# A change to a kernel

A Trainium2 kernel in Tile. Each change is traced through the code before it is run; then its result is given, and at the end why.

## The inputs

From the reference program:

~~~python
D_MODEL = 1024
BATCH = 1
SEQ = 1024
DEPTH = 1
CHUNK = 64
N_BRANCH = 4
BRANCH_W = D_MODEL // N_BRANCH
RMS_EPS = 1e-6
NEG_BIG = -1e30
LOG_FLOOR = 1e-30
HG_HEADS = 4
HG_DK = 128
HG_DV = BRANCH_W // HG_HEADS
POOL_WINDOWS = (2, 4, 8, 16)
POOL_GROUP = BRANCH_W // len(POOL_WINDOWS)
SA_HEADS = 4
SA_DH = BRANCH_W // SA_HEADS
IDX_HEADS = 8
IDX_DH = 64
TOPK_MAX = 256
Q_BLOCK = 128
N_MEM = 256
MEM_HEADS = 4
MEM_DH = BRANCH_W // MEM_HEADS
D_FF = -(-8 * D_MODEL // (3 * 256)) * 256
SPLIT_SIZES = (HG_HEADS * HG_DK, HG_HEADS * HG_DK, BRANCH_W, BRANCH_W,
               BRANCH_W,
               SA_HEADS * SA_DH, SA_DH, SA_DH,
               IDX_HEADS * IDX_DH, IDX_DH, IDX_HEADS,
               MEM_HEADS * MEM_DH)
N_IN = sum(SPLIT_SIZES)
kernel_name = "hybrid_hgrn2_pool_dsa_memxattn_block"
F32 = jnp.float32
_drawn_inputs = setup_inputs
def setup_inputs(seed: int = 0) -> dict:
    key = jax.random.key(seed)
    ks = jax.random.split(key, 18)
    L, D = DEPTH, D_MODEL
    nrm = lambda k, shape, fan: jax.random.normal(k, shape, F32) * (fan ** -0.5)
    gain = lambda k, shape: 1.0 + 0.1 * jax.random.normal(k, shape, F32)
    return {
        "x": jax.random.normal(ks[0], (BATCH, SEQ, D), F32),
        "mem": jax.random.normal(ks[1], (BATCH, N_MEM, D), F32),
        "lb_logits": jax.random.normal(ks[2], (L, HG_HEADS * HG_DK), F32),
        "w_in": nrm(ks[3], (L, D, N_IN), D),
        "w_gate": nrm(ks[4], (L, N_BRANCH, D, D), D),
        "w_branch": nrm(ks[5], (L, N_BRANCH, BRANCH_W, D), BRANCH_W),
        "w_out": nrm(ks[6], (L, D, D), D),
        "hgrn_norm": gain(ks[7], (L, BRANCH_W)),
        "pool_w": nrm(ks[8], (L, len(POOL_WINDOWS), POOL_GROUP, POOL_GROUP), POOL_GROUP),
        "pool_scale": gain(ks[9], (L, BRANCH_W)),
        "w_mem_kv": nrm(ks[10], (L, D, 2 * MEM_HEADS * MEM_DH), D),
        "norm_mem": gain(ks[11], (L, D)),
        "norm_mix_pre": gain(ks[12], (L, D)),
        "norm_mix_post": gain(ks[13], (L, D)),
        "norm_ffn_pre": gain(ks[14], (L, D)),
        "norm_ffn_post": gain(ks[15], (L, D)),
        "w_ffn_gate_up": nrm(ks[16], (L, D, 2 * D_FF), D),
        "w_ffn_down": nrm(ks[17], (L, D_FF, D), D_FF),
    }
def setup_inputs(seed=0):
    import zlib
    import numpy as np
    out = dict(_drawn_inputs(seed))
    spreads = {}
    factors = {'norm_mem': 4.606, 'hgrn_norm': 3.432, 'pool_scale': 2.802}
    for name, (base, spread) in spreads.items():
        noise = np.random.default_rng([zlib.crc32(name.encode()), seed]).standard_normal(out[name].shape)
        drawn = base * np.exp(spread * noise) if base else spread * noise
        out[name] = __import__('jax').numpy.asarray(drawn.astype(out[name].dtype))
    for name, factor in factors.items():
        out[name] = (out[name] * factor).astype(out[name].dtype)
    return out
~~~

## The kernel

This version passes the check below. Parts that the changes do not touch are left out, as marked.

~~~python
from contextlib import ExitStack
import numpy as np
import concourse.bass as bass
import concourse.tile as tile
from concourse import mybir
from concourse.masks import make_identity
from concourse._compat import with_exitstack
F32 = mybir.dt.float32
F32R = mybir.dt.float32r
U8 = mybir.dt.uint8
AF = mybir.ActivationFunctionType
OP = mybir.AluOpType
AX = mybir.AxisListType
D = 1024
T = 1024
HT = 512
NK = D // 128
CH = 64
N_IN = 3016
D_FF = 2816
EPS = 1e-6
NEG = -1e30
POOL_K = ()
DROPPED = -3e38
C_HQ, C_HF, C_HI, C_HG, C_PZ = 0, 512, 1024, 1280, 1536
C_SQ, C_SK, C_SV, C_IQ, C_IK, C_IW, C_MQ = 1792, 2048, 2112, 2176, 2688, 2752, 2760
BR_A, BR_B, BR_C, BR_M = 0, 1, 2, 3
@with_exitstack
def tile_hybrid_block(ctx, tc, x, x_t, mem_t, cols, w_in, w_gate, w_branch, w_out, hgrn_norm,
                      pool_w, w_mem_kv, norm_mix_post, norm_ffn_pre, norm_ffn_post,
                      w_ffn_gate_up, w_ffn_down, out, dbg=None):
    nc = tc.nc
    x, out = x[0], out[0]
    w_in, w_gate, w_branch, w_out = w_in[0], w_gate[0], w_branch[0], w_out[0]
    w_mem_kv, w_fgu, w_fd = w_mem_kv[0], w_ffn_gate_up[0], w_ffn_down[0]
    sb = ctx.enter_context(tc.tile_pool(name="sb", bufs=1))
    ps = ctx.enter_context(tc.tile_pool(name="ps", bufs=1, space=bass.MemoryType.PSUM))
    dr = ctx.enter_context(tc.tile_pool(name="dr", bufs=1, space=bass.MemoryType.DRAM))
    CLASSES = {"b16": 5, "b8": 4, "b4": 6, "t2": 3, "pj": 2}
    def st(shape, dt=F32, name=None, bufs=1, tag=None):
        return sb.tile(shape, dt, name=name, tag=tag or name, bufs=CLASSES.get(tag, bufs))
    PSUM_BUFS = {"A": 4, "B": 2, "C": 2}
    def pt(tag):
        return ps.tile([128, 512], F32, name="ps" + tag, tag="ps" + tag, bufs=PSUM_BUFS[tag])
    def f32(ap):
        return ap.bitcast(F32)
    dma = nc.sync.dma_start
    def debug(name, ap):
        if dbg is not None and name in dbg:
            dma(dbg[name], ap)
    ident = st([128, 128], name="ident")
    ones = st([128, 128], name="ones")
    mhalf = st([128, 8], name="mhalf")
    def bcast_row(src, n):
        return bass.AP(tensor=src.tensor, offset=src.offset, ap=[[0, 128], [1, n]])
    masks = st([128, 6, 32], U8, name="masks")
    def build_masks():
        for l in range(6):
            m = st([128, 128], name="mtmp", tag="t2")
            if l < 5:
                h = 1 << l
                nb = 64 // h
                nc.gpsimd.memset(m, 1.0)
                v = m.rearrange("p (n w) -> p n w", w=2 * h)
                nc.gpsimd.affine_select(out=v, in_=v, pattern=[[-2 * h, nb], [0, 2 * h]], compare_op=OP.is_ge,
                                        fill=0.0, base=0, channel_multiplier=1)
                nc.gpsimd.affine_select(out=v, in_=v, pattern=[[2 * h, nb], [0, 2 * h]], compare_op=OP.is_ge,
                                        fill=0.0, base=h - 1, channel_multiplier=-1)
                nc.gpsimd.memset(v[:, :, 0:h], 0.0)
            else:
                m = ident
            for r in range(4):
                rs = slice(32 * r, 32 * r + 32)
                nc.vector.tensor_copy(masks[rs, l, :], m[rs, rs])
    biasc = st([128, 256], name="biasc")
    invc = st([128, 2, 16], name="invc")
    def build_consts():
        nc.gpsimd.memset(biasc, 0.0)
        nc.gpsimd.memset(biasc[0:64, 192:256], NEG)
        for g in range(4):
            w = 2 << g
            r0 = 64 * (g % 2)
            nc.gpsimd.memset(invc[r0:r0 + 64, g // 2, :], 1.0 / w)
            for t in range(w - 1):
                nc.gpsimd.memset(invc[r0:r0 + 64, g // 2, t:t + 1], 1.0 / (t + 1))
        for z in (hstate, zhalo, att, att32):
            nc.gpsimd.memset(z, 0.0)
    rrow = st([128, HT], name="rrow")
    rcol = st([128, 8], name="rcol")
    colt = st([128, 22], name="colt")
    g_mem, g_pre, pscale, lb_in = colt[:, 0:8], colt[:, 8:16], colt[:, 16:18], colt[:, 18:22]
    hgain = st([128, 256], name="hgain")
    lbt = st([128, 4, 2], name="lbt")
    poolw = st([128, 2, 2, 128], F32R, name="poolw")
    def load_small():
        dma(hgain, bcast_row(hgrn_norm, 256))
        lg = st([128, 8], name="lg")
        nc.vector.tensor_tensor(lg[:, 4:8], lb_in, lb_in, op=OP.subtract)
        nc.scalar.activation(lg[:, 0:4], lg[:, 4:8], AF.Exp)
        rc = st([128, 4], name="lrc")
        nc.vector.reciprocal(rc, lg[:, 0:4])
        nc.vector.tensor_tensor(lg[:, 4:8], lg[:, 0:4], rc, op=OP.mult)
        nc.vector.tensor_tensor(lbt[:, :, 0], lg[:, 4:8], lg[:, 4:8], op=OP.subtract)
        nc.vector.tensor_scalar(lbt[:, :, 1], lbt[:, :, 0], -1.0, 1.0, op0=OP.mult, op1=OP.add)
        pw = st([128, 256], name="pw", tag="t2")
        nc.gpsimd.memset(pw, 0.0)
        for g in range(4):
            r0 = 64 * (g % 2)
            c0 = (g // 2) * 128 + r0
            dma(pw[r0:r0 + 64, c0:c0 + 64], pool_w[0, g])
        hi = poolw[:, 0].rearrange("p a b -> p (a b)")
        lo = poolw[:, 1].rearrange("p a b -> p (a b)")
        nc.scalar.activation(hi, pw, AF.Copy)
        nc.gpsimd.tensor_tensor(lo, pw, f32(hi), op=OP.subtract)
    h1d = [dr.tile([128, D], F32, name=f"h1d{i}", tag=f"h1d{i}") for i in range(8)]
    skd = st([128, 2, T], F32R, name="skd", tag="b8")
    ikh = dr.tile([128, 2, HT], F32, name="ikh", tag="ikh")
    mkd = dr.tile([128, 2, 2, 256], F32, name="mkd", tag="mkd")
    vgd = dr.tile([128, 2, 4, 256], F32, name="vgd", tag="vgd")
    svt = st([128, 8, 64], name="svt")
    iwt = st([128, 8, 8], name="iwt")
    mvt = st([128, 2, 256], name="mvt")
    hstate = st([128, 4, 64], name="hstate")
    zhead = st([128, 16], name="zhead")
    zhalo = st([128, 2, 16], name="zhalo")
    att = st([128, 4, 128], name="att")
    att32 = st([128, 4, 32], name="att32")
    def copy(o, i):
        nc.scalar.activation(o, i, AF.Copy)
    def split_ps(p, hi, lo):
        nc.scalar.activation(hi, p, AF.Copy)
        nc.vector.tensor_tensor(lo, p, f32(hi), op=OP.subtract)
    def times_rstd(o, p):
        nc.vector.tensor_tensor(o, p, rrow, op=OP.mult)
    def twice_silu(o, t, p, scale=0.5):
        nc.scalar.activation(t, p, AF.Tanh, scale=scale)
        nc.vector.scalar_tensor_tensor(o, t, 1.0, p, op0=OP.add, op1=OP.mult)
    def pow_half(ms, w=1):
        r = st([128, 8], name="rstd", bufs=6)
        nc.gpsimd.tensor_tensor(r[:, 0:w], ms, mhalf[:, 0:w], op=OP.pow)
        return r
    def rstd_of(ss, n, w=1):
        ms = st([128, 8], name="ms", bufs=6)
        nc.vector.tensor_scalar(ms[:, 0:w], ss, 1.0 / n, EPS, op0=OP.mult, op1=OP.add)
        return pow_half(ms[:, 0:w], w)
    def mean_eps(ss):
        ms = st([128, 1], name="mse", bufs=10)
        nc.vector.tensor_scalar(ms, ss, 1.0 / D, EPS, op0=OP.mult, op1=OP.add)
        return ms
    def rstd_two(ms0, s1):
        ms = st([128, 8], name="ms", bufs=6)
        nc.vector.tensor_scalar(ms[:, 0:1], s1, 1.0 / D, ms0, op0=OP.mult, op1=OP.add)
        return pow_half(ms[:, 0:1])
    def square_sum(src, junk, name="ss"):
        ss = st([128, 1], name=name, bufs=10)
        nc.scalar.activation(junk, src, AF.Square, accum_out=ss)
        return ss
    def norm_gain(dst, src, gain, junk=None):
        ss = square_sum(src, dst if junk is None else junk)
        r = rstd_of(ss, D)
        nc.vector.scalar_tensor_tensor(dst, src, r[:, 0:1], gain, op0=OP.mult, op1=OP.mult)
    def transpose_in(xn, hi, lo, c0, tag):
        for g in range(2):
            p = pt(tag)
            pv = p.rearrange("p (a b) -> p a b", a=4)
            for a in range(4):
                k = 4 * g + a
                nc.tensor.transpose(pv[:, a, :], xn[:, k * 128:(k + 1) * 128], ident)
            split_ps(pv, hi[:, 4 * g:4 * g + 4, c0:c0 + 128], lo[:, 4 * g:4 * g + 4, c0:c0 + 128])
    side = []
    side_tag = ["A"]
    def spt():
        return pt(side_tag[0])
    def step_side():
        for e in list(side):
            for _ in range(e[1]):
                if next(e[0], "end") == "end":
                    side.remove(e)
                    break
    def start(gen, rate=1):
        e = [gen, rate]
        side.append(e)
        return e
    def need(e):
        if e in side:
            for _ in e[0]:
                pass
            side.remove(e)
    class Unit:
        def __init__(self, loads, shape, mm, evac=None, pre=None, proj=None):
            self.loads, self.shape, self.mm, self.evac = loads, shape, mm, evac
            self.pre, self.proj, self.hold, self.pieces, self.tag = pre, proj, 0, 1, None
        def load(self):
            a, b = self.shape
            raw = st([128, 1024], name="raw", bufs=3)
            self.raw = raw[:, 0:a * b].rearrange("p (a b) -> p a b", a=a)
            for c0, c1, src in self.loads:
                dma(self.raw[:, :, c0:c1], src)
        def pload(self):
            if self.proj is not None:
                self.praw = st([128, 2, 128], name="praw", bufs=3)
                dma(self.praw, self.proj)
        def split(self):
            a, b = self.shape
            hi = st([128, 1024], F32R, name="wh", bufs=3)
            lo = st([128, 1024], F32R, name="wl", bufs=3)
            self.hi = hi[:, 0:a * b].rearrange("p (a b) -> p a b", a=a)
            self.lo = lo[:, 0:a * b].rearrange("p (a b) -> p a b", a=a)
            n = a // self.pieces
            for k in range(0, a, n):
                r = slice(k, k + n)
                eng = nc.vector if k % (2 * n) else nc.gpsimd
                nc.scalar.activation(self.hi[:, r], self.raw[:, r], AF.Copy)
                eng.tensor_tensor(self.lo[:, r], self.raw[:, r], f32(self.hi[:, r]), op=OP.subtract)
        def psplit(self):
            if self.proj is not None:
                pj = st([128, 2, 2, 128], F32R, name="pjw", tag="pj")
                self.phi, self.plo = pj[:, 0], pj[:, 1]
                nc.scalar.activation(self.phi, self.praw, AF.Copy)
                nc.gpsimd.tensor_tensor(self.plo, self.praw, f32(self.phi), op=OP.subtract)
    def kview(w, k0, nk, c0, n):
        return bass.AP(tensor=w.tensor, offset=w.offset + k0 * 128 * w.shape[1] + c0,
                       ap=[[w.shape[1], 128], [128 * w.shape[1], nk], [1, n]])
    def fm_mm(u, p, xh, xl, n=HT, whi=None, wlo=None, nk=NK, n0=0):
        whi = u.hi if whi is None else whi
        wlo = u.lo if wlo is None else wlo
        ns = slice(n0, n)
        for k in range(nk):
            nc.tensor.matmul(p[:, ns], whi[:, k, :], xh[:, k, ns], start=(k == 0), stop=False)
            nc.tensor.matmul(p[:, ns], whi[:, k, :], xl[:, k, ns], start=False, stop=False)
            nc.tensor.matmul(p[:, ns], wlo[:, k, :], xh[:, k, ns], start=False, stop=(k == nk - 1))
    def fm_unit(w, cols, evac, x_of, n=HT, pre=None):
        loads, o = [], 0
        for c, wd in cols:
            loads.append((o, o + wd, kview(w, 0, NK, c, wd)))
            o += wd
        def mm(u):
            u.p = pt(u.tag or "B")
            fm_mm(u, u.p, *x_of(), n)
        return Unit(loads, (NK, 128), mm, evac and (lambda u: evac(u.p)), pre=pre)
    def by_token_halves(u0, u1, x_of):
        ev0, ev1 = u0.evac, u1.evac
        def mm0(u):
            u.p = pt("B")
        def mm1(u):
            u.p = pt("B")
            for n0 in (0, 256):
                for v in (u0, u1):
                    fm_mm(v, v.p, *x_of(), n0 + 256, n0=n0)
        u0.mm, u1.mm, u1.hold = mm0, mm1, 1
        u0.evac, u1.evac = None, lambda u: [ev0(u0), ev1(u1)]
    def tm_units(w, ktiles, k0, cols, xT_of, tags, evac, pre=None, defer=0):
        acc, res, waiting = [], [], []
        n = sum(wd for _, wd in cols)
        nu = ktiles // 2
        for ui in range(nu):
            loads, o = [], 0
            for c, wd in cols:
                loads.append((o, o + wd, kview(w, k0 + 2 * ui, 2, c, wd)))
                o += wd
            def mm(u, ui=ui):
                if ui == 0:
                    acc.extend(pt(t) for t in tags)
                xh, xl = xT_of()
                waiting.append((ui, u))
                if nu - defer <= ui < nu - 1:
                    return
                for t in range(4):
                    ts_ = slice(t * 128, (t + 1) * 128)
                    for vi, v in waiting:
                        for a in range(2):
                            k = 2 * vi + a
                            e = k == ktiles - 1
                            nc.tensor.matmul(acc[t][:, 0:n], xh[:, k, ts_], v.hi[:, a, :], start=(k == 0), stop=False)
                            nc.tensor.matmul(acc[t][:, 0:n], xh[:, k, ts_], v.lo[:, a, :], start=False, stop=False)
                            nc.tensor.matmul(acc[t][:, 0:n], xl[:, k, ts_], v.hi[:, a, :], start=False, stop=e)
                    if defer and ui == nu - 1:
                        evac(acc[t], t)
                waiting.clear()
            def end(u):
                for t in range(4):
                    evac(acc[t], t)
            u = Unit(loads, (2, n), mm, end if ui == nu - 1 and not defer else None, pre=pre if ui == 0 else None)
            u.hold = max(0, ui - (nu - defer)) if defer else 0
            res.append(u)
        return res
    prog = []
    def run():
        units = [e for e in prog if isinstance(e, Unit)]
        n = len(units)
        prog[0](lambda j: units[j].load())
        done = [0, 0]
        def advance(i):
            while done[0] < min(n, i + 3):
                units[done[0]].split()
                done[0] += 1
                if done[0] + 2 < n:
                    units[done[0] + 2].load()
            while done[1] < min(n, i + 2):
                units[done[1]].psplit()
                done[1] += 1
                if done[1] + 2 < n:
                    units[done[1] + 2].pload()
        i = 0
        for e in prog[1:]:
            if not isinstance(e, Unit):
                e()
                continue
            if e.pre is not None:
                e.pre()
            advance(i - e.hold)
            e.mm(e)
            step_side()
            if e.evac is not None:
                e.evac(e)
            i += 1
    S = {}
    def mem_load():
        S["mt"] = st([128, NK, 256], name="memx", tag="b8")
        for a in (0, 4):
            dma(S["mt"][:, a:a + 4], mem_t[a * 128:a * 128 + 512, :].rearrange("(k p) t -> p k t", p=128))
    def mem_front():
        mt = S["mt"]
        memhl = st([128, 2, NK, 256], F32R, name="memhl", tag="b16")
        mh, ml = S["memT"] = memhl[:, 0], memhl[:, 1]
        for k in range(NK):
            gain_split(mt[:, k], g_mem[:, k:k + 1], mh[:, k], ml[:, k])
        nc.scalar.activation(mt, mt, AF.Square)
        for w in (4, 2, 1):
            nc.vector.tensor_tensor(mt[:, 0:w], mt[:, 0:w], mt[:, w:2 * w], op=OP.add)
        S["mrstd"] = st([128, 256], name="mrstd", tag="t2")
        copy(S["mrstd"], rstd_rows(mt[:, 0], "C")[1][:, 0:256])
    def gain_split(x, g, hi, lo):
        nc.scalar.activation(hi, x, AF.Identity, scale=g)
        nc.vector.scalar_tensor_tensor(lo, x, g, f32(hi), op0=OP.mult, op1=OP.subtract)
    def rstd_rows(acc, tag):
        n = acc.shape[-1] // 128
        p = pt(tag)
        for t in range(n):
            nc.tensor.matmul(p[:, t:t + 1], acc[:, t * 128:(t + 1) * 128], ones[:, 0:1], start=True, stop=True)
        rs = rstd_of(p[:, 0:n], D, n)
        p = pt(tag)
        for t in range(n):
            nc.tensor.matmul(p[:, t * 128:(t + 1) * 128], rs[:, t:t + 1].to_broadcast([128, 128]), ident,
                             start=True, stop=True)
        return rs, p
    def ev_mk(c):
        def f(p):
            if c == 0:
                S["mkt"] = st([128, 2, 2, 256], F32R, name="mkt", tag="b4")
            mk = st([128, 256], name="mk", tag="t2")
            nc.vector.tensor_tensor(mk, p[:, 0:256], S["mrstd"], op=OP.mult)
            split_ps(mk, S["mkt"][:, c, 0, :], S["mkt"][:, c, 1, :])
            if c == 1:
                dma(mkd, f32(S["mkt"]))
        return f
    def ev_mv(c):
        def f(p):
            mvT = st([128, 256], name="mvT", tag="t2")
            nc.vector.tensor_tensor(mvT, p[:, 0:256], S["mrstd"], op=OP.mult)
            q = pt("C")
            for t in range(2):
                nc.tensor.transpose(q[:, t * 128:(t + 1) * 128], mvT[:, t * 128:(t + 1) * 128], ident)
            copy(mvt[:, :, c * 128:(c + 1) * 128], q[:, 0:256].rearrange("p (a b) -> p a b", a=2))
        return f
    def load_x(i):
        xt = st([128, D], name="xt", tag="b4")
        dma(xt, x[i * 128:(i + 1) * 128, :])
        return xt
    def load_xt(h, k):
        xt = st([128, 2, HT], name="xt2", tag="b4")
        dma(xt, x_t[k * 128:(k + 2) * 128, h * HT:(h + 1) * HT].rearrange("(k p) t -> p k t", p=128))
        return xt
    def uT_gen(key, h, tag_of, again=False, xts=()):
        xts = list(xts) or [load_xt(h, 0)]
        hi, lo = S[key] = (st([128, NK, HT], F32R, name="uTh", tag="b16"), st([128, NK, HT], F32R, name="uTl", tag="b16"))
        acc = None if again else st([128, HT], name="xss", tag="t2")
        for k in range(0, NK, 2):
            if len(xts) <= k // 2 + 1 < NK // 2:
                xts.append(load_xt(h, k + 2))
            xt = xts[k // 2]
            for a in range(2):
                gain_split(xt[:, a], g_pre[:, k + a:k + a + 1], hi[:, k + a], lo[:, k + a])
            if not again:
                sq = st([128, 2, HT], name="xsq", tag="b4")
                if k in POOL_K:
                    nc.gpsimd.tensor_tensor(sq, xt, xt, op=OP.mult)
                else:
                    nc.scalar.activation(sq, xt, AF.Square)
                nc.vector.tensor_tensor(sq[:, 0] if k else acc, sq[:, 0], sq[:, 1], op=OP.add)
                if k:
                    nc.vector.tensor_tensor(acc, acc, sq[:, 0], op=OP.add)
            if k % 4 == 2:
                yield
        if not again:
            rs, p = rstd_rows(acc, tag_of())
            nc.vector.tensor_copy(rcol[:, 0:4], rs[:, 0:4])
            nc.vector.tensor_scalar(rcol[:, 4:8], rs[:, 0:4], 0.5, None, op0=OP.mult)
            copy(rrow, p)
    def ikd_alloc(h):
        S["ikd"] = st([128, 2, T], F32R, name="ikd", tag="b8")
        if h == 1:
            dma(f32(S["ikd"][:, :, 0:HT]), ikh)
    def ev_skik(h):
        def f(p):
            ikd = S["ikd"]
            c = slice(h * HT, (h + 1) * HT)
            z = st([128, HT], name="zsk", tag="t2")
            times_rstd(z, p)
            copy(skd[0:64, 0, c], z[0:64])
            copy(ikd[64:128, 0, c], z[64:128])
            nc.vector.tensor_tensor(skd[0:64, 1, c], z[0:64], f32(skd[0:64, 0, c]), op=OP.subtract)
            nc.vector.tensor_tensor(ikd[64:128, 1, c], z[64:128], f32(ikd[64:128, 0, c]), op=OP.subtract)
            dma(f32(skd[64:128, :, c]), f32(skd[0:64, :, c]))
            dma(f32(ikd[0:64, :, c]), f32(ikd[64:128, :, c]))
            if h == 0:
                dma(ikh, f32(ikd[:, :, 0:HT]))
        return f
    def stack_evac(p):
        q = st([128, 2, HT], F32R, name="qst", tag="b4")
        z = st([128, HT], name="zq", tag="t2")
        lo = st([128, HT], F32R, name="qlo", tag="t2")
        times_rstd(z, p)
        copy(q[0:64, 0, :], z[0:64])
        copy(q[64:128, 1, :], z[64:128])
        nc.vector.tensor_tensor(lo[0:64], z[0:64], f32(q[0:64, 0, :]), op=OP.subtract)
        nc.vector.tensor_tensor(lo[64:128], z[64:128], f32(q[64:128, 1, :]), op=OP.subtract)
        dma(f32(q[64:128, 0, :]), f32(lo[0:64]))
        dma(f32(q[0:64, 1, :]), f32(lo[64:128]))
        return q
    def ev_iq(h, c):
        def f(p):
            if c == 0:
                score_alloc(h)
            need(S.get(("score", h, c - 2)))
            for g in S.get(("memgen", h), []) if h == 0 else []:
                need(g)
            q = stack_evac(p)
            S["score", h, c] = start(score_gen(h, c, q), 1)
        return f
    def ev_sq(h, c):
        def f(p):
            S["sq", h, c] = stack_evac(p)
        return f
    def score_alloc(h):
        if h == 0:
            t = st([128, 896], name="sc0", tag="b4")
            S["sc", 2], S["sc", 3] = t[:, 0:384], t[:, 384:896]
        else:
            S["sc", 4] = st([128, 768], name="sc4", tag="pj")[:, 0:640]
            S["sc", 5] = st([128, 768], name="sc5", tag="pj")
            t = st([128, 1920], name="sc6", tag="b8")
            S["sc", 6], S["sc", 7] = t[:, 0:896], t[:, 896:1920]
    def score_gen(h, c, q):
        ikd = S["ikd"]
        yield
        for i in ((2, 3) if h == 0 else (4, 5, 6, 7)):
            L = (i + 1) * 128
# ... lines 459 to 477 left out
    def topk_gen(h, budget):
        while any(("score", h, c) not in S or S["score", h, c] in side for c in range(4)):
            yield
        spent = 0.0
        for i in ((2, 3) if h == 0 else (4, 5, 6, 7)):
            sc = S["sc", i]
            L = (i + 1) * 128
            debug(f"sc{i}", sc)
            for r in range(32):
                m8 = st([128, 8], name="m8", bufs=3)
                nc.vector.max(m8, sc)
                nc.vector.match_replace(sc, m8, sc, DROPPED)
                spent += 2 * (L * 1.04e-3 + 0.07)
                if spent > budget:
                    spent -= budget
                    yield
            nc.vector.tensor_scalar(sc, sc, 0.66 * DROPPED, NEG, op0=OP.is_gt, op1=OP.mult)
            S["bias", i] = sc
    def yT_out(on, y, t):
        p = spt()
        for c in range(2):
            nc.tensor.transpose(p[:, c * 128:(c + 1) * 128], on[:, c * 128:(c + 1) * 128], ident)
        pv = p[:, 0:256].rearrange("p (a b) -> p a b", a=2)
        split_ps(pv, y[:, 0, :, t * 128:(t + 1) * 128], y[:, 1, :, t * 128:(t + 1) * 128])
    def dsa_gen(h):
        y = S["yc", h] = st([128, 2, 2, HT], F32R, name="yc", tag="b8")
        for t in range(4):
            i = 4 * h + t
            L = (i + 1) * 128
            if i >= 2:
                while ("bias", i) not in S:
                    yield
            bias = biasc[:, 256 - L:256] if i < 2 else S["bias", i]
            onacc = st([128, 4, 64], name="on", bufs=2)
            nh = 2 if L <= 512 else 1
            for h0 in range(0, 4, nh):
                P = st([128, nh, T // nh], name="P", tag="b4")
                mx = st([128, 4], name="mx", bufs=3)
                sm = st([128, 2], name="sm", bufs=3)
                for j in range(nh):
                    hd = h0 + j
                    q = S["sq", h, hd // 2][:, hd % 2, t * 128:(t + 1) * 128]
                    npc = 0
                    for o in range(0, L, 512):
                        n = min(512, L - o)
                        p = spt()
                        nc.tensor.matmul(p[:, 0:n], q, skd[:, 0, o:o + n], start=True, stop=False)
                        nc.tensor.matmul(p[:, 0:n], q, skd[:, 1, o:o + n], start=False, stop=True)
                        nc.vector.tensor_tensor_reduce(P[:, j, o:o + n], p[:, 0:n], bias[:, o:o + n], 0.125, DROPPED,
                                                       op0=OP.add, op1=OP.max, accum_out=mx[:, j + npc:j + npc + 1])
                        npc += 1
                    if npc == 2:
                        nc.vector.tensor_tensor(mx[:, 0:1], mx[:, 0:1], mx[:, 1:2], op=OP.max)
                nc.vector.tensor_scalar(mx[:, 2:2 + nh], mx[:, 0:nh], -1.0, None, op0=OP.mult)
                for j in range(nh):
                    nc.scalar.activation(P[:, j, 0:L], P[:, j, 0:L], AF.Exp, bias=mx[:, 2 + j:3 + j],
                                         accum_out=sm[:, j:j + 1])
                yield
                PT = st([128, 8, 128], name="PT", tag="b4")
                todo = [(j, b) for j in range(nh) for b in range(i + 1)]
                for g in range(0, len(todo), 4):
                    m = min(4, len(todo) - g)
                    p = spt()
                    for a in range(m):
                        j, b = todo[g + a]
                        nc.tensor.transpose(p[:, a * 128:(a + 1) * 128], P[:, j, b * 128:(b + 1) * 128], ident)
                    copy(PT[:, g:g + m, :], p[:, 0:m * 128].rearrange("p (a b) -> p a b", a=m))
                yield
                po = spt()
                rc = st([128, 2], name="rc1", bufs=2)
                for j in range(nh):
                    for b in range(i + 1):
                        nc.tensor.matmul(po[:, j * 64:(j + 1) * 64], PT[:, j * (i + 1) + b, :], svt[:, b, :],
                                         start=(b == 0), stop=(b == i))
                nc.vector.reciprocal(rc[:, 0:nh], sm[:, 0:nh])
                for j in range(nh):
                    nc.vector.tensor_scalar(onacc[:, h0 + j, :], po[:, j * 64:(j + 1) * 64], rc[:, j:j + 1], None,
                                            op0=OP.mult)
            yield
            yT_out(onacc.rearrange("p a b -> p (a b)"), y, t)
        debug(f"yc{h}", f32(y).rearrange("p a b c -> p (a b c)"))
    def ev_mq(h, c):
        def f(p):
            q = st([128, 2, HT], F32R, name="mqs", tag="b4")
            z = st([128, HT], name="zmq", tag="t2")
            times_rstd(z, p)
            split_ps(z, q[:, 0, :], q[:, 1, :])
            S["mq", h, c] = q
            if c == 1 and h == 1:
                go_mem(h)
        return f
    def go_mem(h):
        S["memgen", h] = [start(mem_gen(h, (0, 2)), 1), start(mem_gen(h, (1, 3), 1), 1)]
    def mem_gen(h, tiles, lag=0):
# ... lines 572 to 575 left out
        for t in tiles:
            tt = slice(t * 128, (t + 1) * 128)
            P = st([128, 4, 256], name="P", tag="b4")
# ... lines 579 to 596 left out
            PT = st([128, 8, 128], name="PT", tag="b4")
# ... lines 598 to 618 left out
    def ev_hg(h):
        def f(p, t):
            if t == 0:
                if h == 0:
                    S["vg"] = st([128, 2, 4, 256], name="vg", tag="b8")
                    S["hg"] = S["vg"][:, 1]
                else:
                    S["hg"] = st([128, 4, 256], name="hgx", tag="b4")
            hg = S["hg"]
            sg = st([128, 256], name="hsg", tag="t2")
            r, half_r = rcol[:, t:t + 1], rcol[:, 4 + t:5 + t]
            twice_silu(sg, sg, p[:, 0:256], half_r)
            nc.vector.scalar_tensor_tensor(hg[:, t, :], sg, half_r, hgain, op0=OP.mult, op1=OP.mult)
            nc.vector.tensor_scalar(iwt[:, 4 * h + t, :], p[:, 256:264], r, 8 ** -0.5 / 8, op0=OP.mult, op1=OP.mult)
            if h == 1 and t == 3:
                dma(vgd[:, 1], hg)
        return f
    def ev_hi(h):
        def f(p, t):
            if t == 0:
                S["hi"] = S["vg"][:, 0] if h == 0 else st([128, 4, 256], name="hix", tag="b4")
            r = rcol[:, t:t + 1]
            nc.scalar.activation(S["hi"][:, t, :], p[:, 0:256], AF.Identity, scale=r)
            nc.vector.tensor_scalar(svt[:, 4 * h + t, :], p[:, 256:320], r, None, op0=OP.mult)
            if t == 3:
                if h == 1:
                    dma(vgd[:, 0], S["hi"])
                else:
                    S["v_ready", 0] = True
        return f
    def vg_reload():
        S["vg"] = st([128, 2, 4, 256], name="vg", tag="b8")
        dma(S["vg"], vgd)
        S["v_ready", 1] = True
    def ev_hf(h, hd):
        def f(p):
            need(S.get(("hgrn", h, hd - 1)))
            k, sg, fb = S["hw"][:, 0, :], S["hw"][:, 4, :], S["hw"][:, 5, :]
            times_rstd(sg, p)
            nc.scalar.activation(sg, sg, AF.Sigmoid)
            lb, om = lbt[:, hd, 0:1], lbt[:, hd, 1:2]
            nc.vector.tensor_scalar(k, sg, -1.0, 1.0, op0=OP.mult, op1=OP.add)
            nc.vector.tensor_scalar(k, k, om, 0.5, op0=OP.mult, op1=OP.mult)
            nc.vector.tensor_scalar(sg, sg, om, lb, op0=OP.mult, op1=OP.add)
            big = 2.0 ** 40
            nc.vector.tensor_scalar(fb, sg, big, float(np.float32(1e-30)) * big, op0=OP.mult, op1=OP.max)
            nc.vector.tensor_scalar(fb, fb, 1.0, None, op0=OP.min)
            nc.vector.tensor_scalar(sg, sg, 1.0 / big, None, op0=OP.max)
            S["hf"] = (sg, fb)
        return f
    def ev_hq(h, hd):
        def f(p):
            q, sg = S["hw"][:, 1, :], S["hw"][:, 6, :]
            times_rstd(q, p)
            twice_silu(q, sg, q)
            S["hgrn", h, hd] = start(hgrn_gen(h, hd, *S["hf"]), 1)
        return f
    def c4(ap):
        return ap.rearrange("p (a b) -> p a b", a=4)
    def hgrn_gen(h, hd, fa, fb):
# ... lines 679 to 681 left out
        nc.scalar.activation(fb, fb, AF.Ln)
        nc.gpsimd.tensor_tensor(fa, fa, fb, op=OP.add)
        for c in range(4):
            s = slice(c * 128, (c + 1) * 128)
# ... lines 686 to 688 left out
        def levels(ls):
            def views(i, l):
                w = 2 << l
                return [a.rearrange("p (n w) -> p n w", w=w) for a in (b, hw[:, 4 + i, :], k, q)]
            for i, l in enumerate(ls):
                H = 1 << l
# ... lines 695 to 700 left out
            for i, l in enumerate(ls):
                H = 1 << l
# ... lines 703 to 706 left out
        def gram32(todo):
            p = spt()
            pv = p.rearrange("p (l c t) -> p l c t", l=4, c=4)
            for j, (l, a, c) in enumerate(todo):
                for i in range(16):
                    s = slice(i * 32, i * 32 + 32)
                    r = 32 * (i % 4)
                    nc.tensor.matmul(pv[r:r + 32, j, i // 4, :], a[:, s], c[:, s], start=True, stop=True,
                                     tile_position=(0, r))
            for j, (l, a, c) in enumerate(todo):
                nc.vector.copy_predicated(att32, masks[:, l, None, :].to_broadcast([128, 4, 32]), pv[:, j])
        X = levels((0, 1, 2))
        yield
        gram32([(l, X[l], X[l]) for l in (0, 1, 2)] + [(5, k, q)])
        X = levels((3, 4, 5))
        yield
        gram32([(l, X[l - 3], X[l - 3]) for l in (3, 4)])
        for r in range(4):
            rs = slice(32 * r, 32 * r + 32)
            nc.vector.tensor_copy(att[rs, :, rs], att32[rs])
        p = spt()
        pv = c4(p[:, 0:128])
# ... lines 729 to 732 left out
        for r in (0, 64):
            nc.vector.tensor_copy(att[r:r + 32, :, r + 32:r + 64], pv[r:r + 32])
        X = levels((6,))[0]
        e1, e2 = hw[:, 5, :], hw[:, 6, :]
# ... lines 737 to 741 left out
        nc.vector.tensor_copy(el, c4(e1)[:, :, 127:128])
        nc.gpsimd.tensor_tensor(q, q, e1, op=OP.mult)
        nc.vector.tensor_tensor(k, k, e2, op=OP.mult)
        yield
        p = spt()
        pv = c4(p[:, 0:256])
        for c in range(4):
            nc.tensor.matmul(pv[0:64, c, :], X[:, c * 128:c * 128 + 64], X[:, c * 128 + 64:c * 128 + 128],
                             start=True, stop=True, tile_position=(0, 0))
        nc.vector.tensor_copy(att[0:64, :, 64:128], pv[0:64])
        p = spt()
        for c in range(4):
# ... lines 754 to 766 left out
        Sv = st([128, 4, 64], name="hSv")
        nc.gpsimd.tensor_copy(Sv[:, 0, :], hstate[:, hd, :])
        for c in range(4):
            dst = Sv[:, c + 1, :] if c < 3 else hstate[:, hd, :]
            nc.vector.scalar_tensor_tensor(dst, Sv[:, c, :], el[:, c, :], pv[:, c, :], op0=OP.mult, op1=OP.add)
        yield
        p = spt()
        pv = c4(p[:, 0:256])
        for c in range(4):
            nc.tensor.matmul(pv[:, c, :], att[:, c, :], v[:, c, vs], start=True, stop=False)
            nc.tensor.matmul(pv[:, c, :], qc[:, c, :], Sv[:, c, :], start=False, stop=True)
        sq = st([128, 4, 64], name="hsq", tag="t2")
# ... lines 779 to 786 left out
        if hd % 2 == 1:
# ... lines 788 to 794 left out
            if hd == 3:
                debug(f"ya{h}", f32(y).rearrange("p a b c -> p (a b c)"))
    def ev_pz(h, c):
        def f(p):
            z = st([128, 528], name="pz", tag="b4")
            nc.gpsimd.tensor_copy(z[:, 0:16], zhalo[:, c, :])
            times_rstd(z[:, 16:528], p)
            nc.gpsimd.tensor_copy(zhalo[:, c, :], z[:, 512:528])
            S["pool", h, c] = start(pool_gen(h, c, z), 1)
        return f
    def pool_gen(h, c, z):
# ... lines 806 to 809 left out
        def add(o, i, sh, lo, r0=0):
            nc.vector.tensor_tensor(o[r0:128, lo:528], i[r0:128, lo:528], i[r0:128, lo - sh:528 - sh], op=OP.add)
# ... lines 812 to 842 left out
        if c == 1:
            debug(f"yb{h}", f32(y).rearrange("p a b c -> p (a b c)"))
    def gate_units(h, br, ykey, fs, first=False, last=False, pre=None):
        res = []
        for f in fs:
            def mm(u):
                u.p, u.q = pt("B"), pt("C")
                fm_mm(u, u.p, *S["uT"])
                y = S[ykey, h]
                fm_mm(u, u.q, y[:, 0], y[:, 1], whi=u.phi, wlo=u.plo, nk=2)
            def evac(u, f=f):
                if first and f == 0:
                    S["merged"] = st([128, NK, HT], name="merged", tag="b16")
                m = S["merged"][:, f, :]
                sg = st([128, HT], name="sig", tag="t2")
                times_rstd(sg, u.p)
                nc.scalar.activation(sg, sg, AF.Tanh, scale=0.5)
                o = m if first else sg
                nc.vector.scalar_tensor_tensor(o, sg, 1.0, u.q, op0=OP.add, op1=OP.mult)
                if first:
                    return
                nc.gpsimd.tensor_tensor(m, m, sg, op=OP.add)
                if last:
                    if f == 0:
                        S["mT"] = (st([128, NK, HT], F32R, name="mTh", tag="b16"),
                                   st([128, NK, HT], F32R, name="mTl", tag="b16"))
                    hi, lo = S["mT"][0][:, f, :], S["mT"][1][:, f, :]
                    nc.scalar.activation(hi, m, AF.Copy, scale=0.5)
                    nc.vector.scalar_tensor_tensor(lo, m, 0.5, f32(hi), op0=OP.mult, op1=OP.subtract)
            res.append(Unit([(0, 128, kview(w_gate[br], 0, NK, f * 128, 128))], (NK, 128), mm, evac,
                            pre=pre if f == fs[0] else None, proj=kview(w_branch[br], 0, 2, f * 128, 128)))
        return res
    def stag(tag):
        def f():
            side_tag[0] = tag
        return f
    def wout_units(h):
        res = []
        for ch in range(2):
            def evac(p, t, ch=ch):
                cs = slice(ch * 512, (ch + 1) * 512)
                if ch == 0 and t == 0:
                    side_tag[0] = "A"
                    S["wo"] = st([128, 4, D], name="wo", tag="b16")
                    g = S["gains"] = st([128, 2, D], name="gains", tag="b8")
                    dma(g[:, 0, :], bcast_row(norm_mix_post, D))
                    dma(g[:, 1, :], bcast_row(norm_ffn_pre, D))
                ss = square_sum(p, st([128, HT], name="wjunk", tag="t2"), name="wss")
                S["wss", t, ch] = ss if ch else mean_eps(ss)
                nc.vector.tensor_tensor(S["wo"][:, t, cs], p, S["gains"][:, 0, cs], op=OP.mult)
                if ch == 1:
                    h1_tile(h, t)
            res += tm_units(w_out, NK, 0, [(ch * 512, 512)], lambda: S["mT"], "BBCC" if ch else "AAAA", evac,
                            pre=stag("A" if ch else "C"), defer=2 * ch)
        return res
    def h1_tile(h, t):
        if t == 0:
            S["h1x"] = {0: load_x(4 * h)}
        if t < 3:
            S["h1x"][t + 1] = load_x(4 * h + t + 1)
        wo = S["wo"][:, t, :]
        r = rstd_two(S["wss", t, 0], S["wss", t, 1])
        un = S["un", t] = st([128, D], name="un", tag="b4")
        nc.vector.scalar_tensor_tensor(wo, wo, r[:, 0:1], S["h1x"][t], op0=OP.mult, op1=OP.add)
        dma(h1d[4 * h + t], wo)
        norm_gain(un, wo, S["gains"][:, 1, :])
    def u2_gen(h, tag):
        S["u2T"] = (st([128, NK, HT], F32R, name="u2h", tag="b16"), st([128, NK, HT], F32R, name="u2l", tag="b16"))
        for t in range(4):
            transpose_in(S["un", t], S["u2T"][0], S["u2T"][1], t * 128, tag)
            yield
    def ffn_units(h, groups, late):
        res = []
        f0 = 0
        for gi, n in enumerate(groups):
            last = gi == len(groups) - 1
            def ev_g(j, fp):
                def f(p):
                    if fp == 0 and j == 0:
                        S["hT"] = (st([128, 8, HT], F32R, name="hTh", tag="b16"),
                                   st([128, 8, HT], F32R, name="hTl", tag="b16"))
                    sg = S["silu", j] = st([128, HT], name="silu", tag="t2")
                    twice_silu(sg, sg, p)
                return f
            def ev_u(j, fp):
                def f(p):
                    sg = S["silu", j]
                    nc.vector.scalar_tensor_tensor(sg, sg, 0.5, p, op0=OP.mult, op1=OP.mult)
                    hh, hl = S["hT"][0][:, fp + j, :], S["hT"][1][:, fp + j, :]
                    copy(hh, sg)
                    nc.gpsimd.tensor_tensor(hl, sg, f32(hh), op=OP.subtract)
                return f
            for fp in range(n):
                c = (f0 + fp) * 128
                res.append(fm_unit(w_fgu, [(c, 128)], ev_g(0, fp), lambda: S["u2T"]))
                res.append(fm_unit(w_fgu, [(D_FF + c, 128)], ev_u(0, fp), lambda: S["u2T"]))
                if h == 1 and gi == 0 and fp == 0:
                    by_token_halves(res[0], res[1], lambda: S["u2T"])
            if last:
                res.append(late)
            for ch in range(2):
                def evac(p, t, ch=ch, gi=gi, last=last):
                    side_tag[0] = "A"
                    if gi == 0 and ch == 0 and t == 0:
                        S["acc"] = st([128, 4, D], name="acc", tag="b16")
                    cs = slice(ch * 512, (ch + 1) * 512)
                    o = S["acc"][:, t, cs]
                    if gi == 0:
                        copy(o, p)
                    else:
                        nc.vector.tensor_tensor(o, p, o, op=OP.add)
                    if last:
                        if ch == 0 and t == 0:
                            S["fgain"] = st([128, D], name="fgain", tag="b4")
                            dma(S["fgain"], bcast_row(norm_ffn_post, D))
                        ss = square_sum(o, st([128, HT], name="wjunk", tag="t2"), name="wss")
                        S["fss", t, ch] = ss if ch else mean_eps(ss)
                        if ch == 0:
                            nc.vector.tensor_tensor(o, o, S["fgain"][:, cs], op=OP.mult)
                        else:
                            g = st([128, HT], name="og", tag="t2")
                            nc.vector.tensor_tensor(g, o, S["fgain"][:, cs], op=OP.mult)
                            final_tile(h, t, g)
                res += tm_units(w_fd, n, f0, [(ch * 512, 512)], lambda: S["hT"], "BBCC" if ch else "AAAA", evac,
                                pre=stag("A" if ch else "C"), defer=3 if last and ch == 1 and h == 1 else 0)
            f0 += n
        return res
    def final_tile(h, t, g):
        i = 4 * h + t
        if t == 0:
            S["fh"] = {}
        for j in range(t, min(t + 2, 4)):
            if j not in S["fh"]:
                S["fh"][j] = st([128, D], name="ht", tag="b4")
                dma(S["fh"][j], h1d[4 * h + j])
        a = S["acc"][:, t, :]
        r = rstd_two(S["fss", t, 0], S["fss", t, 1])
        for c in range(2):
            cs = slice(c * 512, (c + 1) * 512)
            nc.vector.scalar_tensor_tensor(a[:, cs], g if c else a[:, cs], r[:, 0:1], S["fh"][t][:, cs], op0=OP.mult, op1=OP.add)
            dma(out[i * 128:(i + 1) * 128, cs], a[:, cs])
    def all_of(gen):
        for _ in gen:
            pass
    def XT():
        return S["uT"]
    def wu(c, evac, pre=None):
        return fm_unit(w_in, [(c, 128)], evac, XT, pre=pre)
    def skik(h):
        return fm_unit(w_in, [(C_SK, 64), (C_IK, 64)], ev_skik(h), XT)
    def head(h, hd):
        return [wu(C_HF + 128 * hd, ev_hf(h, hd)), wu(C_HQ + 128 * hd, ev_hq(h, hd))]
    def thg(h):
        return tm_units(w_in, NK, 0, [(C_HG, 256), (C_IW, 8)], XT, "AAAA", ev_hg(h), pre=stag("C")) + [stag("A")]
    def thi(h):
        return tm_units(w_in, NK, 0, [(C_HI, 256), (C_SV, 64)], XT, "AAAA", ev_hi(h), pre=stag("C")) + [stag("A")]
    def iq(h):
        return [wu(C_IQ + 128 * c, ev_iq(h, c)) for c in range(4)]
    def two(c0, ev, h):
        return [wu(c0 + 128 * c, ev(h, c)) for c in range(2)]
    def mix_alloc(h):
        ymb = st([128, 2, 2, 2, HT], F32R, name="ymb", tag="b16")
        S["ym", h], S["yb", h] = ymb[:, 0], ymb[:, 1]
        S["hw"] = st([128, 8, HT], name="hw", tag="b16")
    def needs(*keys):
        def f():
            for k in keys:
                e = S[k]
                for g in (e if isinstance(e[0], list) else [e]):
                    need(g)
        return f
    def begin0(load):
        nc.scalar.dma_start(colt, cols)
        xts = [load_xt(0, 0)]
        load(0)
        xts += [load_xt(0, k) for k in (2, 4, 6)]
        load(1)
        mem_load()
        load(2)
        nc.vector.memset(ones, 1.0)
        nc.vector.memset(mhalf, -0.5)
        make_identity(nc, ident)
        all_of(uT_gen("uT", 0, lambda: "C", xts=xts))
        ikd_alloc(0)
    kv_units = [fm_unit(w_mem_kv, [(c * 128, 128)], (ev_mk(c) if c < 2 else ev_mv(c - 2)), lambda: S["memT"], n=256)
                for c in range(4)]
    prog.append(begin0)
    first = [skik(0)] + head(0, 0)
    first[0].pieces = first[1].pieces = 4
    for u in first:
        u.tag = "A"
    prog += first[:1] + [mem_front, load_small, build_consts, build_masks, lambda: mix_alloc(0)] + first[1:]
    prog += two(C_MQ, ev_mq, 0) + kv_units + [lambda: go_mem(0)]
    prog += thg(0) + iq(0)
    def go_topk(h, budget):
        def f():
            S["topk", h] = start(topk_gen(h, budget), 1)
        return f
    def go_dsa(h, rate):
        def f():
            S["dsa", h] = start(dsa_gen(h), rate)
        return f
    prog += [go_topk(0, 2.2)] + two(C_PZ, ev_pz, 0) + thi(0)
    prog += two(C_SQ, ev_sq, 0) + [go_dsa(0, 1)] + head(0, 1)
    prog += [needs(("memgen", 0))] + gate_units(0, BR_M, "ym", range(8), first=True)
    prog += head(0, 2) + [needs(("pool", 0, 0), ("pool", 0, 1))] + gate_units(0, BR_B, "yb", range(8))
    prog += head(0, 3) + [needs(("topk", 0), ("dsa", 0))] + gate_units(0, BR_C, "yc", range(8))
    prog += [needs(*(("hgrn", 0, i) for i in range(4)))] + gate_units(0, BR_A, "ya", range(8), last=True)
    def start_u1():
        S["u1"] = start(uT_gen("uT", 1, lambda: side_tag[0]), 1)
    prog += [start_u1] + wout_units(0)
    def front1():
        need(S["u1"])
        ikd_alloc(1)
        S["u2", 0] = start(u2_gen(0, "C"), 1)
    prog += [front1] + thg(1) + [needs(("u2", 0))] + [skik(1)] + iq(1) + [go_topk(1, 4.2)] + thi(1) + two(C_SQ, ev_sq, 1)
    def late0():
        S["u1b"] = start(uT_gen("uT", 1, lambda: side_tag[0], again=True), 1)
    prog += [go_dsa(1, 1)] + ffn_units(0, (8, 8, 6), late0)
    def rest1():
        need(S["u1b"])
        need(S["topk", 1])
        need(S["dsa", 1])
        mix_alloc(1)
        vg_reload()
        S["mkt"] = st([128, 2, 2, 256], F32R, name="mkt", tag="b4")
        dma(f32(S["mkt"]), mkd)
    prog += [rest1] + head(1, 0) + two(C_MQ, ev_mq, 1) + gate_units(1, BR_C, "yc", range(5), first=True)
    prog += head(1, 1) + gate_units(1, BR_C, "yc", range(5, 8), first=True) + two(C_PZ, ev_pz, 1)
    prog += [needs(("memgen", 1))] + gate_units(1, BR_M, "ym", range(2)) + head(1, 2)
    prog += gate_units(1, BR_M, "ym", range(2, 8)) + [needs(("pool", 1, 0), ("pool", 1, 1))] + gate_units(1, BR_B, "yb", range(1))
    prog += head(1, 3) + gate_units(1, BR_B, "yb", range(1, 8))
    prog += [needs(*(("hgrn", 1, i) for i in range(4)))] + gate_units(1, BR_A, "ya", range(8), last=True)
    prog += wout_units(1)
    prog += [lambda: all_of(u2_gen(1, "A"))] + ffn_units(1, (8, 8, 6), lambda: None)
    run()
_INS = ['x', 'x_t', 'mem_t', 'cols', 'w_in', 'w_gate', 'w_branch', 'w_out', 'hgrn_norm', 'pool_w', 'w_mem_kv',
        'norm_mix_post', 'norm_ffn_pre', 'norm_ffn_post', 'w_ffn_gate_up', 'w_ffn_down']
_OUTS = [((1, 1024, 1024), 'float32')]
def lay_out(inputs):
    a = {k: np.asarray(v) for k, v in inputs.items()}
    a["x_t"], a["mem_t"] = a["x"][0].T, a["mem"][0].T
    a["cols"] = np.concatenate([a[k][0].reshape(-1, 128).T
                                for k in ("norm_mem", "norm_mix_pre", "pool_scale", "lb_logits")], axis=1)
    return {k: np.ascontiguousarray(a[k]) for k in _INS}
def kernel(**inputs):
    import concourse.bacc as _bacc
    from concourse.bass_utils import run_bass_kernel_spmd as _run
    nc = _bacc.Bacc("TRN2", target_bir_lowering=False, num_devices=1)
    arrays, args = {}, []
    for name, a in lay_out(inputs).items():
        arrays[f"in_{name}_dram"] = a
        args.append(nc.dram_tensor(f"in_{name}_dram", a.shape, mybir.dt.from_np(a.dtype), kind="ExternalInput").ap())
    for i, (shape, dtype) in enumerate(_OUTS):
        dt = mybir.dt.from_np(np.dtype(dtype))
        args.append(nc.dram_tensor(f"out_{i}_dram", shape, dt, kind="ExternalOutput").ap())
    with tile.TileContext(nc) as tc:
        tile_hybrid_block(tc, *args)
    r = _run(nc, [arrays], core_ids=[0])
    return r.results[0]["out_0_dram"]
~~~

## The check

Each version is built for the chip and then run in the instruction-level simulator with its race detector on. The run must end, and the outputs must be finite and agree with the reference within bounds. A version can fail by a data race, a semaphore race, a deadlock, NaN or inf, wrong values, a read of memory that it has not written, or a refusal by the build. The simulator fills memory that was never written with NaN and refuses most reads of bytes that still belong to an earlier tile. Tile gives a tile its slot at its first write; tiles of one tag take their slots in the order in which the code first writes them, while other ready work may be reordered; a deadlock over slots is found when the kernel is built.

## Change 1, to the kernel above

~~~diff
--- before.py
+++ after.py
@@ -83,7 +83,7 @@
             nc.gpsimd.memset(invc[r0:r0 + 64, g // 2, :], 1.0 / w)
             for t in range(w - 1):
                 nc.gpsimd.memset(invc[r0:r0 + 64, g // 2, t:t + 1], 1.0 / (t + 1))
-        for z in (hstate, zhalo, att, att32):
+        for z in (hstate, att, att32):
             nc.gpsimd.memset(z, 0.0)
     rrow = st([128, HT], name="rrow")
     rcol = st([128, 8], name="rcol")
@@ -194,8 +194,10 @@
             a, b = self.shape
             raw = st([128, 1024], name="raw", bufs=3)
             self.raw = raw[:, 0:a * b].rearrange("p (a b) -> p a b", a=a)
-            for c0, c1, src in self.loads:
-                dma(self.raw[:, :, c0:c1], src)
+            n = a // self.pieces
+            for k in range(0, a, n):
+                for c0, c1, src in self.loads:
+                    dma(self.raw[:, k:k + n, c0:c1], src[:, k:k + n])
         def pload(self):
             if self.proj is not None:
                 self.praw = st([128, 2, 128], name="praw", bufs=3)
@@ -1012,7 +1014,7 @@
                     need(g)
         return f
     def begin0(load):
-        nc.scalar.dma_start(colt, cols)
+        dma(colt, cols)
         xts = [load_xt(0, 0)]
         load(0)
         xts += [load_xt(0, k) for k in (2, 4, 6)]
@@ -1024,16 +1026,18 @@
         make_identity(nc, ident)
         all_of(uT_gen("uT", 0, lambda: "C", xts=xts))
         ikd_alloc(0)
+        mix_alloc(0)
+        nc.gpsimd.memset(zhalo, 0.0)
     kv_units = [fm_unit(w_mem_kv, [(c * 128, 128)], (ev_mk(c) if c < 2 else ev_mv(c - 2)), lambda: S["memT"], n=256)
                 for c in range(4)]
     prog.append(begin0)
-    first = [skik(0)] + head(0, 0)
+    first = two(C_PZ, ev_pz, 0) + [skik(0)]
     first[0].pieces = first[1].pieces = 4
     for u in first:
         u.tag = "A"
-    prog += first[:1] + [mem_front, load_small, build_consts, build_masks, lambda: mix_alloc(0)] + first[1:]
+    prog += [load_small, build_consts] + first[:1] + [mem_front] + first[1:] + [build_masks]
     prog += two(C_MQ, ev_mq, 0) + kv_units + [lambda: go_mem(0)]
-    prog += thg(0) + iq(0)
+    prog += thg(0) + head(0, 0) + iq(0)
     def go_topk(h, budget):
         def f():
             S["topk", h] = start(topk_gen(h, budget), 1)
@@ -1042,7 +1046,7 @@
         def f():
             S["dsa", h] = start(dsa_gen(h), rate)
         return f
-    prog += [go_topk(0, 2.2)] + two(C_PZ, ev_pz, 0) + thi(0)
+    prog += [go_topk(0, 2.2)] + thi(0)
     prog += two(C_SQ, ev_sq, 0) + [go_dsa(0, 1)] + head(0, 1)
     prog += [needs(("memgen", 0))] + gate_units(0, BR_M, "ym", range(8), first=True)
     prog += head(0, 2) + [needs(("pool", 0, 0), ("pool", 0, 1))] + gate_units(0, BR_B, "yb", range(8))
~~~

### Trace

**Step 1. The diff by hunk.**
- `build_consts`: `zhalo` leaves the list of zeroed tiles.
- `Unit.load`: each load is cut into `pieces` DMAs along dim 1 of a `raw` slot (tag `raw`, 3 slots).
- `begin0`: the load of `colt` moves from the scalar queue to the sync queue.
- `begin0`, end: `mix_alloc(0)` (two tiles of `b16`) and a GpSimd memset of `zhalo` are added.
- `first` becomes pz0, pz1, skik, with PSUM tag A. `load_small` and `build_consts` precede pz0, `mem_front` follows it, and `build_masks` follows skik.
- `head(0, 0)` moves between `thg(0)` and `iq(0)`, on tag B.
- The later pz pair of half 0 is removed.

**Step 2. Is the whole `raw` slot still loaded?** For pz0 and pz1, `shape` is (8, 128) and `pieces` is 4, so n = 2 and k runs 0, 2, 4, 6. The pieces write `self.raw[:, k:k + n, 0:128]` as [128, 2, 128]. The source `src[:, k:k + n]` comes from `kview`, whose pattern is [3016, 128], [128·3016, 8], [1, 128], so it gives the same shape. The last piece covers rows 6 and 7. For skik, pieces is 1, n is 8, and two column loads of 64 fill 128 columns. A `tm_units` unit has a = 2, n = 2 and one trip. `pieces` is set while `prog` is built, and `load` runs later in `run()`. Every element that `split` reads is written.

**Step 3. Unit numbering.** `units` is taken from the new `prog`, so `load(0)`, `load(1)` and `load(2)` are pz0, pz1 and skik. At i = 0 `advance` splits 0, 1 and 2, and after each split loads 3, 4 and 5 into the three `raw` slots. For `wh`, split 3 comes at i = 1, after the mm of unit 0 has been emitted. The depth is three, as `bufs=3` allows. The projection counter starts at 0 and first issues `pload` for unit 3. Units 0 to 2 have `proj` None, so none is missed. The final units are handled by the unchanged `min(n, ...)`.

**Step 4. `colt` on another queue.** `gain_split` reads `g_pre`, a slice of `colt`. The Trainium skill (DMA: Bandwidth & Descriptors) says that being on one queue does not order dependent DMAs, and that completion semaphores do. Tile derives a wait from the write of `colt` to each read, whichever queue issues the write. `dma` is a plain copy, legal on sync.

**Step 5. Who writes each thing that pz0 reads?** `ev_pz` runs `nc.gpsimd.tensor_copy(z[:, 0:16], zhalo[:, c, :])`. `nc.gpsimd.memset(zhalo, 0.0)` in `begin0` covers all of [128, 2, 16] first, and both sit in SBUF. `times_rstd` reads `rrow`, written by `copy(rrow, p)` inside `all_of(uT_gen(...))` in `begin0`. The copy back into `zhalo[:, c, :]` comes later. Does a later memset wipe the halo before half 1? The removal from `build_consts` means that no memset of it follows. The move is consistent with that removal.

**Step 6. What can `pool_gen` need?** Its body is partly left out, so only its likely operands can be located. `poolw` is filled by `load_small`, `invc` by `build_consts`, both ahead of pz0. `pscale` is in `colt`. `S["yb", 0]` is bound by `mix_alloc(0)` in `begin0`, before the generator is created. The `poolw` writes are an ACT copy and a GpSimd subtract on SBUF, as before. Its gate consumer still has `needs(("pool", 0, 0), ("pool", 0, 1))`.

**Step 7. `b16` slots.** Five exist. The early owners are `uTh`, `uTl`, `ymb`, `hw` and `memhl`, exactly five. All five fit together whatever the order. The next new one, `merged`, comes in the BR_M gates, after the four `kv_units` have read `memhl`. That closes without a cycle.

**Step 8. `b8` slots.** `memx` is written first, then `skd`, `ikd`, `vg`: four. `yc` is written by `dsa_gen`, after the last read of `memx` in `mem_front`. The set is unchanged.

**Step 9. `t2` slots.** `mrstd` is pinned from `mem_front` to `ev_mv(1)`, which leaves two. `pw` is released by `load_small` before that, and `mtmp` is transient. `ev_skik` uses one tile. `ev_mq` uses one. `ev_hf` and `hgrn_gen` no longer overlap `mrstd`, while `pool_gen` now may. Its `t2` use is not printed.

**Step 10. `b4` slots.** Six exist. After the `xt2` and `xsq` tiles retire, `pz` for c = 0 and c = 1 are held by the pool generators. Then `mqs` twice and `mkt` are held until `mem_gen` has run. Could the pool generators want further `b4` tiles after those three are pinned? pool0 has been stepped in the mm of pz1, skik, mq0 and mq1 before `ev_mk(0)` writes `mkt`; pool1 has been stepped three times. That leaves one slot beside two `pz` and three pinned tiles if neither pool has finished. In the earlier place `sc0` was pinned instead, and `thi(0)` gave about four steps. Temporaries and yields of `pool_gen` are left out, so no cycle can be shown; this remains the open risk.

**Step 11. PSUM.** pz0, pz1 and skik take tag A, four slots, each read by its evac at once. `pool_gen` may take A through `spt()`. `mem_front` takes C. `thg(0)` takes four A tiles after its `pre` has set `side_tag` to C, and `stag("A")` restores it before `head(0, 0)`. Live tiles never share a bank, so no conflict appears.

**Step 12. `head(0, 0)` later.** `ev_hf` reads `lbt` and `S["hw"]`, both ready. `hgrn_gen` reads `masks`, `att` and `att32`; `build_masks` and `build_consts` are earlier. `S["vg"]` exists from `thg(0)`. `S["v_ready", 0]` is still set in `thi(0)`, before `ev_hf(0, 1)` calls `need` on head 0. `ev_hf(0, 0)` calls `need(None)`, which does nothing. `hstate` is zeroed earlier. The memory generators do not use `hw` in any printed line, and `ev_iq(0, 0)` still drains them before scores.

**Step 13. Values.** The pz arithmetic is the same with a zero halo in half 0, and head order 0, 1, 2, 3 is kept. `by_token_halves` and the h = 1 path are untouched.

**Step 14. Forecast.** No printed line shows an unwritten read or an unordered pair. The riskiest new access is the first read of `zhalo` in `ev_pz`, closed by `nc.gpsimd.memset(zhalo, 0.0)` in `begin0`. The leftover risk is a slot deadlock on `b4` or `t2` from pool temporaries beside `mqs`, `mkt` and `mrstd`, which would be found at build. The expectation is that the version passes.

Verdict before the run: it passes the check (chance of passing: 77 in 100).

### Result

The version passed the check.

## Why change 1 passed

A near version read memory that it had not written, or went out of bounds:

~~~text
RuntimeError: Attempt to read data for sbuf tensor invc_68 (id: 11) accessed memory that's uninitialized
~~~

From that version to this one:

~~~diff
--- before.py
+++ after.py
@@ -1036,5 +1036,5 @@
     for u in first:
         u.tag = "A"
-    prog += first[:1] + [mem_front] + first[1:] + [load_small, build_consts, build_masks]
+    prog += [load_small, build_consts] + first[:1] + [mem_front] + first[1:] + [build_masks]
     prog += two(C_MQ, ev_mq, 0) + kv_units + [lambda: go_mem(0)]
     prog += thg(0) + head(0, 0) + iq(0)
~~~

The easiest place to break was `pool_gen`'s read of `invc`. `ev_pz` starts `pool_gen` in the evac of a pz unit, and `step_side()` advances it after the mm of each later unit. With pz0 as the first unit, the generator already runs after the mm of pz1. Which step reads `invc` is not printed, so the safe order is to write its operands before pz1. `prog += [load_small, build_consts] + first[:1] + [mem_front] + first[1:] + [build_masks]` ensures this: the `invc` memsets and the `poolw` writes are emitted before pz0.

The near version listed `load_small, build_consts, build_masks` after `first[1:]`, so the generator was stepped after the mm of pz1 and of skik with no earlier write of `invc` in the code. Its message names `invc_68` as uninitialized. The rule comes from the code and the message: a reader emitted before the writer has no write to depend on. `pool_gen`'s reading line is left out; the message supplies the read. `zhalo` has its own memset in `begin0`, and `build_masks` can stay late because the printed use of `masks` is in `hgrn_gen`, which starts with the later `head(0, 0)`.

On a chip. No chip run of this version is shown, and a pass in the simulator leaves that open.

The trace in hindsight. The forecast was right. Step 6 decided it: `poolw` and `invc` are filled "both ahead of pz0".

Step 10 is false in its counts. It says pool0 "has been stepped in the mm of pz1, skik, mq0 and mq1 before `ev_mk(0)`" and pool1 "three times". `step_side()` also runs after the first kv unit's mm, before its evac, so the calls are five and four.

Step 14 ranks the `zhalo` read as riskiest; the near run failed on `invc`, which step 6 had closed.

Steps 6, 9, 10 and 12 rested partly on left-out lines. The pass settles the doubt of steps 10 and 14 about a deadlock over `b4` or `t2` slots: the build found none.

To carry over. When a unit that starts a side generator moves earlier in `prog`, list every constant the generator reads and check that its writer is emitted before the first later unit whose `step_side()` can advance it.
